# A change to a kernel

A Trainium2 kernel in raw Bass. Each change is traced through the code before it is run; then its result is given, and at the end why.

## The inputs

From the reference program:

~~~python
D_MODEL = 1024
BATCH = 1
SEQ = 512
DEPTH = 2
N_MIXERS = 2
N_META = 16
EXPAND = 2
E_POOL = EXPAND * D_MODEL
POOL_WINDOWS = (2, 4, 8, 16)
N_POOL_GROUPS = len(POOL_WINDOWS)
POOL_GROUP_DIM = E_POOL // N_POOL_GROUPS
E_HGRN = EXPAND * D_MODEL
HGRN_HEAD_DIM = 128
N_HGRN_HEADS = E_HGRN // HGRN_HEAD_DIM
CHUNK = 64
PAD_FRONT = (-N_META) % CHUNK
N_POOL_LAYERS = (DEPTH + 1) // 2
N_HGRN_LAYERS = DEPTH // 2
EPS = 1e-6
N_Q_HEADS = 8
N_KV_HEADS = 2
HEAD_DIM = 64
ATTN_WIDTH = N_Q_HEADS * HEAD_DIM
KV_WIDTH = N_KV_HEADS * HEAD_DIM
WINDOW = 128
ATTN_BLOCK = 128
GMLP_GROUPS = 4
GMLP_GROUP_DIM = 128
GMLP_WIDTH = GMLP_GROUPS * GMLP_GROUP_DIM
CHUNK_2 = 128
SPLITS = (ATTN_WIDTH, KV_WIDTH, KV_WIDTH, ATTN_WIDTH,
          GMLP_WIDTH, GMLP_WIDTH, GMLP_WIDTH, D_MODEL, D_MODEL)
IN_WIDTH = sum(SPLITS)
ALPHA = (2 * DEPTH) ** 0.25
BETA = (8 * DEPTH) ** -0.25
LN_EPS = 1e-5
_drawn_inputs = setup_inputs
def setup_inputs(seed=0):
    out = dict(first_inputs(seed))
    for name, value in second_inputs(seed + 1).items():
        if name != "x":
            out[name + "_2"] = value
    return out
def setup_inputs(seed=0):
    import zlib
    import numpy as np
    out = dict(_drawn_inputs(seed))
    spreads = {}
    factors = {'b_in_2': 8.0,
     'attn_sinks_2': 200.0,
     'gmlp_ln_g_2': 53.878,
     'gmlp_ln_b_2': 50.789,
     'w_spatial_2': 3.029,
     'b_spatial_2': 53.983,
     'b_out_2': 2.807,
     'w_branch_attn_2': 4.01}
    for name, (base, spread) in spreads.items():
        noise = np.random.default_rng([zlib.crc32(name.encode()), seed]).standard_normal(out[name].shape)
        drawn = base * np.exp(spread * noise) if base else spread * noise
        out[name] = __import__('jax').numpy.asarray(drawn.astype(out[name].dtype))
    for name, factor in factors.items():
        out[name] = (out[name] * factor).astype(out[name].dtype)
    return out
~~~

## The kernel

This version passes the check below. Parts that the changes do not touch are left out, as marked.

~~~python
from contextlib import ExitStack
import concourse.bass as bass
from concourse import mybir
F32 = mybir.dt.float32
F32R = mybir.dt.float32r
I32 = mybir.dt.int32
ALU = mybir.AluOpType
ACT = mybir.ActivationFunctionType
AX_X = mybir.AxisListType.X
P = 128
D = 1024
KT = D // P
META = 16
SEQ = 512
T = META + SEQ
TH = T // 2
NG = 4
GT = 4
E = 2048
NH = E // P
CH = SEQ // P
LEVELS = 7
EPS = 1e-6
LN_EPS = 1e-5
DEPTH = 2
# ... lines 26 to 36 left out
NW0, NW1, FNW, PSC, ONW, LBA, LBB, N_V1 = 0, 8, 16, 24, 40, 56, 72, 88
# ... lines 38 to 56 left out
    for stage, count in (("q", 4), ("k", 1), ("v", 1), ("za", 4), ("u", 4)):
# ... lines 58 to 67 left out
A_PLAN = plan_a()
C_PLAN, C_PIECES, C_UNITS = plan_c()
A_ITERS, A_PIECES, A_UNITS = 2, 28, len(A_PLAN)
PAIR_UNITS = [("f", 0), ("f", 1), ("q", 0), ("q", 1), ("i", 0), ("i", 1), ("g", 0), ("g", 1)]
OUT_UNITS = 8
C_STEPS = C_UNITS + 2
PA, UA = 0, KT
PB, UB = PA + A_ITERS * A_PIECES, UA + A_ITERS * A_UNITS
B_PIECES, B_STEPS = 20, 24
PC, UC = PB + NG * B_PIECES, UB + NG * B_STEPS
def program(nc, a, out):
    with ExitStack() as ctx:
        def sb(name, shape, dt=F32, where=ctx):
            return where.enter_context(nc.sbuf_tensor(name, shape, dt))
        def sem(name):
            return ctx.enter_context(nc.semaphore(name))
        acc = [ctx.enter_context(nc.psum_tensor(f"acc{s}", [P, 2, 512], F32)) for s in range(2)]
        aux = ctx.enter_context(nc.psum_tensor("aux", [P, 2, 512], F32))
        aux2 = ctx.enter_context(nc.psum_tensor("aux2", [P, 2, 512], F32))
        h = sb("h", [P, KT, T])
        xhi = sb("xhi", [P, KT, T], F32R)
        xlo = sb("xlo", [P, KT, T], F32R)
# ... lines 90 to 93 left out
        vec1 = sb("vec1", [P, N_V1])
        vec2 = sb("vec2", [P, N_V2])
        ones_d = sb("ones_d", [P, P])
        sq = [sb(f"sq{s}", [P, T]) for s in range(2)]
        rstd = sb("rstd", [P, T])
        xn = [sb(f"xn{s}", [P, T]) for s in range(2)]
# ... lines 100 to 102 left out
        with ExitStack() as in_a:
            xt = sb("xt", [P, CH, D], where=in_a)
            mt = sb("mt", [META, D], where=in_a)
# ... lines 106 to 108 left out
            vpad = [sb(f"vpad{s}", [P, META + T], where=in_a) for s in range(2)]
# ... lines 110 to 113 left out
            sga = [sb(f"sga{s}", [P, T], where=in_a) for s in range(2)]
            ga = sb("ga", [P, GT, T], where=in_a)
# ... lines 116 to 119 left out
        with ExitStack() as in_b:
# ... lines 121 to 124 left out
            qb = heads("qb", [P, SEQ])
            ib = heads("ib", [P, T])
            gb = heads("gb", [P, SEQ])
            tb = [{m: sb(f"tb{m}_{x}", [P, T // m if m <= META else SEQ // m], where=in_b)
                   for m in (2, 4, 8, 16, 32, 64, 128)} for x in range(2)]
            sgb = [sb(f"sgb{x}", [P, T], where=in_b) for x in range(2)]
            snb = [sb(f"snb{x}", [P, T], where=in_b) for x in range(2)]
# ... lines 132 to 182 left out
        hi_ready, lo_ready, lin_done = sem("hi_ready"), sem("lo_ready"), sem("lin_done")
        acc_done = [sem(f"acc_done{s}") for s in range(2)]
        const_landed, x_landed = sem("const_landed"), sem("x_landed")
        c_landed, mask_landed = sem("c_landed"), sem("mask_landed")
        ones_ready, pads_ready = sem("ones_ready"), sem("pads_ready")
        vec_full, vec_ready = sem("vec_full"), sem("vec_ready")
        lb_step, lb_exp = sem("lb_step"), sem("lb_exp")
        sq_ready, sq_used, ms_ready = sem("sq_ready"), sem("sq_used"), sem("ms_ready")
        rstd_ready, xn_ready = sem("rstd_ready"), sem("xn_ready")
# ... lines 192 to 201 stand in the diff
        kv_full, st_ready = sem("kv_full"), sem("st_ready")
        o_full, o2_ready, on_ready = sem("o_full"), sem("o2_ready"), sem("on_ready")
        ot_turned, hm_ready, hr_ready = sem("ot_turned"), sem("hm_ready"), sem("hr_ready")
        zb_ready, zbhi_ready, zblo_ready = sem("zb_ready"), sem("zbhi_ready"), sem("zblo_ready")
# ... lines 206 to 209 left out
        asc_full, asc_ready, arow = sem("asc_full"), sem("asc_ready"), sem("arow")
        aexp, aprob = sem("aexp"), sem("aprob")
        apt_full, apt_ready, ao_full = sem("apt_full"), sem("apt_ready"), sem("ao_full")
        ya_ready, yahi_ready, yalo_ready = sem("ya_ready"), sem("yahi_ready"), sem("yalo_ready")
        vgb_ready, vgg_ready, vgn, vgr_ready = (sem("vgb_ready"), sem("vgg_ready"), sem("vgn"),
                                                sem("vgr_ready"))
        mix_full, yg_step = sem("mix_full"), sem("yg_step")
# ... lines 217 to 221 left out
        passed = {"sp": sem("passed_sp"), "pool": sem("passed_pool"), "dve": sem("passed_dve")}
# ... lines 223 to 234 left out
        def split_hi(act, kind, m, before, landed, freed):
            act.wait_ge(raw_landed[(m // 2) % RAW], landed)
            if freed is not None:
                act.wait_ge(lin_done, freed)
            act.activation(piece(whi, kind, m), raw_view(kind, m), ACT.Copy).then_inc(hi_ready, 1)
# ... lines 240 to 243 left out
        def landed_ab(before, m):
            return before * 4 + 16 * (m // 4 + 1)
# ... lines 246 to 249 left out
        def unit(pe, slot, kind, m, half, K, rhs, tokens, k_wait=None, mid=None):
# ... lines 251 to 253 left out
            for n, (bank, t0, w) in enumerate(parts):
# ... lines 255 to 261 left out
                if mid is not None and n == 0 and tokens == T:
                    mid()
            mm.then_inc(lin_done, 1)
        def of_x(k, t0, w):
            return xhi[:, k, t0:t0 + w], xlo[:, k, t0:t0 + w]
        def acc_all(slot):
# ... lines 268 to 286 stand in the diff
                pe.wait_ge(sq_ready, 8 * v + k + 1)
                for bank, t0, w in parts:
                    mm = pe.matmul(aux[:, bank, 0:w], ones_d[:, :], sq[k % 2][:, t0:t0 + w],
                                   start=(k == 0), stop=(k == KT - 1))
                mm.then_inc(sq_used, 1)
        def inverse_vector(dve, v, src, dst, eps, tokens):
            dve.tensor_scalar(dst, src, eps, None, ALU.add).then_inc(ms_ready, 1)
# ... lines 294 to 320 stand in the diff
        def h_after_out(step0, unit0):
            return lambda eng, k: eng.wait_ge(acc_done[k % 2], unit0 // 2 + k // 2 + 1)
        def q_after(pair, level, x):
            return pair * 2 * (LEVELS + 1) + 2 * level + x + 1
        def k_after(pair, level, x, blocks=False):
# ... lines 326 to 344 left out
        def b_tensor_step(pe, s, pair, par):
            for x in range(2):
                big, small = aux2[:, x, :], aux[:, x, :]
                if s == 0:
                    pe.wait_ge(on_ready, 1 + 2 * pair)
                    pe.wait_ge(zb_ready, 1 + 2 * pair)
                    for c in range(CH):
                        pe.transpose(big[:, P * c:P * c + P],
                                     ib[par][x][:, META + P * c:META + P * c + P], ident[:, :])
                    pe.transpose(small[0:META, 0:P], ib[par][x][:, 0:META], ident[:, :]).then_inc(vt_full, 1)
                elif s <= LEVELS + 1:
# ... lines 356 to 361 stand in the diff
                        if level > 1:
                            pe.wait_ge(k_step, k_after(pair, level - 1, x))
                        pe.wait_ge(sc_done, 16 * pair + 2 * (level - 1) + x + 1)
                    m = 2 ** (level - 1) if level else None
                    for c in range(CH):
                        keys = kb[par][x][:, META + P * c:META + P * c + P]
                        q = qb[par][x][:, P * c:P * c + P]
                        if level == 0:
                            dst = small[:, P * c:P * c + P]
                        else:
                            q = second_halves(q, m)
                            dst = small[:, 64 * c:64 * c + 64].rearrange("p (b m) -> p b m", m=m)
# ... lines 374 to 405 left out
        def b_vector_step(dve, s, pair, par):
            if 1 <= s <= LEVELS + 1:
                level = s - 1
                for x in range(2):
# ... lines 410 to 427 left out
                    dst = ab[x][:, :, :].rearrange("p c (b two m) -> p c b two m", two=2, m=m)[:, :, :, 1, :]
# ... lines 429 to 431 left out
            elif s == LEVELS + 3:
                for x in range(2):
# ... lines 434 to 436 left out
                    dve.tensor_copy(st[x][:, 0, :], aux[:, x, 0:P]).then_inc(st_ready, 1)
                    for c in range(CH - 1):
                        dve.wait_ge(st_ready, 8 * pair + 4 * x + c + 1)
                        dve.scalar_tensor_tensor(out=st[x][:, c + 1, :], in0=st[x][:, c, :],
                                                 scalar=tb[x][128][:, c:c + 1],
                                                 in1=aux[:, x, P * (c + 1):P * (c + 2)],
                                                 op0=ALU.mult, op1=ALU.add).then_inc(st_ready, 1)
            elif s == LEVELS + 4:
                dve.wait_ge(o2_ready, 2 * pair + 2)
                dve.tensor_scalar(om[:, 8:16], om[:, 0:8], 1.0 / P, EPS, ALU.mult, ALU.add)\
                   .then_inc(hm_ready, 1)
                dve.wait_ge(hm_ready, 2 * pair + 1)
                dve.reciprocal(om[:, 16:24], om[:, 8:16]).then_inc(hm_ready, 1)
# ... lines 450 to 455 stand in the diff
                       .then_inc(zb_ready, 1)
                for x in range(2):
                    dve.wait_ge(zbhi_ready, 2 * pair + x + 1)
                    dve.tensor_tensor(zlob[:, 2 * par + x, :], og[x][:, :], zhib[:, 2 * par + x, :],
                                      ALU.subtract).then_inc(zblo_ready, 1)
        def b_scalar_step(act, s, pair, par):
            if s == 0:
                for x in range(2):
                    act.wait_ge(vt_full, 2 * pair + x + 1)
                    act.activation(vt[x][:, :, :], aux2[:, x, :].rearrange("p (c d) -> p c d", c=CH),
                                   ACT.Copy).then_inc(vt_ready, 1)
                    act.activation(vtm[x][:, :], aux[0:META, x, 0:P], ACT.Copy).then_inc(vt_ready, 1)
# ... lines 468 to 473 left out
            elif s == LEVELS + 4:
# ... lines 475 to 483 left out
                for x in range(2):
                    for c in range(CH):
                        r = CH * x + c
                        done = act.activation(xn[x][:, P * c:P * c + P], aux2[:, x, P * c:P * c + P], ACT.Copy,
                                              scale=om[:, 24 + r:25 + r])
                    done.then_inc(on_ready, 1)
            elif s == LEVELS + 5:
                for x in range(2):
                    act.wait_ge(zb_ready, 1 + 2 * pair + x + 1)
                    act.activation(zhib[:, 2 * par + x, :], og[x][:, :], ACT.Copy).then_inc(zbhi_ready, 1)
        def pair_units(i, part):
            if part == "first":
# ... lines 496 to 501 stand in the diff
        STEP_OF = {}
        FREED = {}
# ... lines 504 to 515 left out
        for stage, index, kind, m, half, u in C_PLAN:
# ... lines 517 to 520 left out
        def c_slots():
            att = pv = 0
            order = []
            for entry in C_PLAN:
                stage, index, kind, m, half, u = entry
                for q in range(4 if kind == "vg" else 1):
                    side = []
# ... lines 528 to 557 left out
        def _(sp):
            def const(dst, src):
                sp.dma_start(dst, src).then_inc(const_landed, 16)
# ... lines 561 to 566 left out
            const(rows2[BIN:BOUT, :], a["b_in_2"].rearrange("l (k p) -> (l k) p", p=P))
            const(rows2[BOUT:LNG, :], a["b_out_2"].rearrange("l (k p) -> (l k) p", p=P))
# ... lines 569 to 577 stand in the diff
                    g = 2 * i + gg
                    srcs = [("k8", w_in_a[:, :, bass.ds(512 * g + 256 * c, 256)]) for c in range(2)]
                    srcs += [("k8", w_in_a[:, :, bass.ds(E + 512 * g + 256 * c, 256)]) for c in range(2)]
                    srcs += [("k4", w_grp[:, bass.ds(GT * g, GT), :])]
                    srcs += [("k4", w_out_a[:, bass.ds(GT * g, GT), 512 * c:512 * c + 512]) for c in range(2)]
# ... lines 583 to 603 left out
            with sp.Fori(0, DEPTH) as i:
                before = PC + C_PIECES * i
                chunks = []
                for stage, index, kind, m, half, u in C_PLAN:
# ... lines 608 to 615 left out
                    elif kind == "k4":
                        src = w_bra if stage == "bra" else w_brg
# ... lines 618 to 630 left out
        def _(pool):
# ... lines 632 to 657 left out
            with pool.Fori(0, DEPTH) as i:
# ... lines 659 to 674 left out
                wait_apart(pool, "pool", (acc_done[0], c_done(i, 4)))
# ... lines 676 to 680 left out
        def _(pe):
# ... lines 682 to 684 left out
            pe.wait_ge(x_landed, 16 * (CH + 1))
            for k in range(KT):
                pe.wait_ge(acc_done[k % 2], k // 2)
                for c in range(CH):
                    pe.transpose(acc[k % 2][:, 0, P * c:P * c + P], xt[:, c, P * k:P * k + P], ident[:, :])
                pe.transpose(acc[k % 2][:, 1, 0:META], mt[:, P * k:P * k + P], ident[0:META, 0:META])\
                  .then_inc(lin_done, 1)
            pe.wait_ge(ones_ready, 1)
            norm_tensor(pe, 0, T)
            with pe.Fori(0, A_ITERS) as i:
                for u, (gg, stage, n, kind, m, half) in enumerate(A_PLAN):
                    G = 2 * i + gg
                    pe.wait_ge(acc_done[u % 2], UA // 2 + (A_UNITS // 2) * i + u // 2)
                    pe.wait_ge(lo_ready, PA + A_PIECES * i + m + 1 + CREDIT)
                    if stage == "grp":
                        rhs = lambda k, t0, w: (uhi[:, k, t0:t0 + w], ulo[:, k, t0:t0 + w])
                        k_wait = (lambda k: pe.wait_ge(ulo_ready, 4 * G + k + 1)) if n == 0 else None
                    elif stage == "out":
                        rhs = lambda k, t0, w: (zhia[:, k, t0:t0 + w], zloa[:, k, t0:t0 + w])
                        k_wait = (lambda k: pe.wait_ge(zalo_ready, 4 * G + k + 1)) if n == 0 else None
# ... lines 705 to 711 stand in the diff
                def side():
                    nonlocal slot
                    if process is not None and 1 <= slot <= STEPS:
# ... lines 715 to 729 stand in the diff
                    pe.wait_ge(acc_done[n % 2], u0h + n // 2)
                    pe.wait_ge(lo_ready, p0 + n // 2 + 1 + CREDIT)
                    unit(pe, n % 2, "k4", n // 2, n % 2, GT, z, SEQ,
                         (lambda k: pe.wait_ge(zblo_ready, 4 * g + k + 1)) if n == 0 else None)
            b_pair(None, "first", None)
# ... lines 735 to 805 left out
            with pe.Fori(0, DEPTH) as i:
                for (stage, index, kind, m, half, u), q, side in C_ORDER:
# ... lines 808 to 810 left out
                    if stage == "vg":
# ... lines 812 to 814 left out
                        for c in range(CH):
                            for kk in range(2):
                                k, t0 = 2 * q + kk, META + P * c
# ... lines 818 to 821 left out
                    else:
# ... lines 823 to 832 left out
                        else:
                            rhs = of_x
                            if u == 0:
                                k_wait = lambda k: pe.wait_ge(xlo_ready, 16 + 8 * i + k + 1)
                        unit(pe, u % 2, kind, m, half, GT if kind == "k4" else KT, rhs, SEQ, k_wait)
                        if stage == "wo" and index:
                            mean_part(i, index - 1)
                    for what, n in side:
                        side_tensor(i, what, n)
                mean_part(i, KT - 1)
                for k in range(KT):
# ... lines 844 to 850 stand in the diff
                    mm = pe.transpose(acc[c % 2][:, k // 4, P * (k % 4):P * (k % 4) + P],
                                      h[:, k, META + P * c:META + P * c + P], ident[:, :])
                mm.then_inc(ot_full, 1)
        @block.scalar
# ... lines 855 to 870 stand in the diff
                freed = [max(n + 1 for n, e in enumerate(A_PLAN) if e[4] == f) for f in range(A_PIECES)]
                at = freed[m - PIECES] if m >= PIECES else m - PIECES + 1
                split_hi(act, kinds[m], m, None, 4 * PA + 4 * A_PIECES * i + 16 * (m // 4 + 1),
                         UA + A_UNITS * i + at)
            def u_hi(G, n):
                act.wait_ge(win_step, 1 + 24 * G + 6 * n + 6)
                act.activation(uhi[:, n, :], pu[n % 2][:, :], ACT.Copy).then_inc(uhi_ready, 1)
            with act.Fori(0, A_ITERS) as i:
                for u, (gg, stage, n, kind, m, half) in enumerate(A_PLAN):
# ... lines 880 to 894 stand in the diff
                    if stage == "v" and n or stage == "gate" and n == 0:
                        u_hi(G, (n - 1) % 4)
# ... lines 897 to 908 stand in the diff
                    if process is not None and 1 <= slot <= STEPS:
                        b_scalar_step(act, slot - 1, *process)
# ... lines 911 to 929 stand in the diff
            def b_out_splits(u0, p0, ahead):
                for n in range(1, OUT_UNITS, 2):
                    m = n // 2 + AHEAD
                    if m < 4 or ahead:
                        act.wait_ge(lin_done, u0 + n + 1)
# ... lines 935 to 937 left out
            with act.Fori(0, NG - 1) as i:
                b_pair(i, "odd", (2 * i, 0), "k8")
                b_pair(i, "even", (2 * i + 1, 1), "k4")
                b_out_splits(UB + 24 + B_STEPS * i, PB + 24 + B_PIECES * i, True)
            b_pair(NG - 1, "odd", (2 * (NG - 1), 0), "k4")
# ... lines 943 to 950 stand in the diff
                split_hi(act, C_KIND[m], m, None, landed, freed)
            def att_scalar(i, s):
# ... lines 953 to 962 left out
            def att_scalar_turned(i, s):
                if 1 <= s <= len(ATT):
                    b = ATT[s - 1][1]
                    act.wait_ge(apt_full, 16 * i + s)
                    z, first = (s - 1) % 2, (0 if b else 1)
# ... lines 968 to 974 left out
            with act.Fori(0, DEPTH) as i:
# ... lines 976 to 979 left out
                for (stage, index, kind, m, half, u), q, side in C_ORDER:
# ... lines 981 to 1022 left out
                    for what, s in side:
                        if what == "att":
                            att_scalar_turned(i, s)
                        elif what == "vtc":
                            act.wait_ge(vtc_full, i + 1)
                            act.activation(vtc[:, :, :], aux2[:, 0, :].rearrange("p (c d) -> p c d", c=CH),
                                           ACT.Copy).then_inc(vtc_ready, 1)
                        elif what == "mix":
                            act.wait_ge(yg_step, 1 + 12 * i + 3 * s + 3)
                            act.activation(ygh[:, s, :], xn[s % 2][:, 0:SEQ], ACT.Copy).then_inc(yghi_ready, 1)
# ... lines 1033 to 1035 left out
                    if stage == "brg":
                        act.wait_ge(m_ready, 8 * i + index + 1)
                        act.activation(mhi[:, index, :], gac[:, n, :], ACT.Copy).then_inc(mhi_ready, 1)
                for k in range(KT):
                    act.wait_ge(xc_ready, 8 * i + k + 1)
                    if k >= 2:
                        act.wait_ge(sq_used, 24 + 8 * i + k - 1)
                    act.activation(sq[k % 2][:, 0:SEQ], h[:, k, META:T], ACT.Square).then_inc(sq_ready, 1)
# ... lines 1044 to 1050 stand in the diff
                if c >= 2:
                    act.wait_ge(out_sent[c % 2], 16 * (c // 2))
                act.activation(outt[:, c % 2, 0:512], acc[c % 2][:, 0, :], ACT.Copy).then_inc(ot_ready, 1)
# ... lines 1054 to 1060 stand in the diff
            dve.tensor_copy(vec1[:, :], aux2[:, 0, 0:N_V1]).then_inc(vec_ready, 1)
            dve.wait_ge(vec_full, 2)
            dve.tensor_copy(vec2[:, :], aux2[:, 1, 0:N_V2]).then_inc(vec_ready, 1)
            dve.wait_ge(vec_ready, 2)
            for l in range(DEPTH):
                dve.tensor_scalar(qbias[:, 4 * l:4 * l + 4], vec2[:, NIN2 * l:NIN2 * l + 4], ATT_SCALE, None,
                                  ALU.mult).then_inc(vec_ready, 1)
# ... lines 1068 to 1070 left out
            dve.tensor_tensor(lbt[:, 1, :], l0, lbt[:, 0, :], ALU.subtract).then_inc(lb_step, 1)
            dve.tensor_tensor(lbt[:, 2, :], l1, lbt[:, 0, :], ALU.subtract).then_inc(lb_step, 1)
# ... lines 1073 to 1077 left out
            dve.tensor_tensor(lbt[:, 0, :], lbt[:, 3, :], lbt[:, 6, :], ALU.mult).then_inc(lb_step, 1)
            dve.tensor_tensor(lbt[:, 1, :], lbt[:, 4, :], lbt[:, 6, :], ALU.mult).then_inc(lb_step, 1)
            dve.wait_ge(lb_step, 7)
            dve.tensor_tensor(lbt[:, 2, :], lbt[:, 0, :], lbt[:, 1, :], ALU.add).then_inc(lb_step, 1)
            dve.wait_ge(lb_step, 8)
# ... lines 1083 to 1103 stand in the diff
                            return buf[:, META - by:META - by + T]
                        if n:
                            dve.wait_ge(win_step, 1 + w0)
                        dve.tensor_tensor(shifted(spad[0], 0), shifted(v, 1), shifted(v, 0), ALU.add)\
                           .then_inc(win_step, 1)
                        for j, by in enumerate((2, 4, 8)):
                            dve.wait_ge(win_step, 1 + w0 + j + 1)
                            src, dst = spad[j % 2], spad[1 - j % 2]
                            dve.scalar_tensor_tensor(out=shifted(dst, 0), in0=shifted(src, by), scalar=coef(j),
                                                     in1=shifted(src, 0), op0=ALU.mult, op1=ALU.add)\
                               .then_inc(win_step, 1)
                        dve.wait_ge(win_step, 1 + w0 + 4)
                        dve.tensor_tensor(spad[1][:, META:2 * META], spad[1][:, META:2 * META],
                                          pool_c[:, bass.ds(G, 1), 4:20].rearrange("p g c -> p (g c)"),
                                          ALU.mult).then_inc(win_step, 1)
                        dve.wait_ge(win_step, 1 + w0 + 5)
                        if n >= 2:
                            dve.wait_ge(ulo_ready, 4 * G + n - 1)
                        dve.scalar_tensor_tensor(out=pu[slot][:, :], in0=shifted(spad[1], 0), scalar=coef(3),
# ... lines 1123 to 1133 stand in the diff
                                                 scalar=vec1[:, bass.ds(PSC + GT * G + n, 1)],
                                                 in1=halves(ga[:, n, :]), op0=ALU.mult, op1=ALU.mult)\
                           .then_inc(acc_done[slot], 1)
                    else:
                        dve.wait_ge(lin_done, UA + A_UNITS * i + u + 1)
                        dve.tensor_tensor(halves(h[:, n, :]), acc_all(slot), halves(h[:, n, :]), ALU.add)\
                           .then_inc(acc_done[slot], 1)
                    if kind == "k8" or half == 1:
                        split_lo(dve, A_KINDS[m + AHEAD], m + AHEAD, PA + A_PIECES * i)
                    if stage == "v" and n or stage == "gate" and n == 0:
                        u_lo(G, (n - 1) % 4)
                    if stage == "grp":
# ... lines 1146 to 1152 stand in the diff
                slot = 0
                def side():
                    nonlocal slot
# ... lines 1156 to 1187 stand in the diff
                    dve.tensor_tensor(h[:, n, META:T], acc[n % 2][:, 0, :], h[:, n, META:T], ALU.add)\
                       .then_inc(acc_done[n % 2], 1)
                    m = n // 2 + AHEAD
                    if n % 2 and (m < 4 or ahead):
                        split_lo_at(p0, m, "k4" if m < 4 else "k8")
# ... lines 1193 to 1195 left out
            with dve.Fori(0, NG - 1) as i:
                b_pair(i, "odd", (2 * i, 0), "k8")
                b_pair(i, "even", (2 * i + 1, 1), "k4")
                b_out(UB + 24 + B_STEPS * i, PB + 24 + B_PIECES * i, True)
            b_pair(NG - 1, "odd", (2 * (NG - 1), 0), "k4")
# ... lines 1201 to 1207 stand in the diff
                    p, b = ATT[s]
                    lo, z = (0 if b else P), s % 2
                    dve.wait_ge(asc_full, base + s + 1)
                    for x in range(2):
                        dve.scalar_tensor_tensor(out=sc[z][:, x, lo:], in0=nd[:, lo:], scalar=SLOPES[2 * p + x],
                                                 in1=aux[:, 0, 2 * P * x + lo:2 * P * (x + 1)],
                                                 op0=ALU.mult, op1=ALU.add).then_inc(asc_ready, 1)
                    dve.wait_ge(asc_ready, 1 + 2 * (base + s) + 2)
# ... lines 1216 to 1220 left out
                    dve.tensor_scalar(sm[z][:, 2, :], sm[z][:, 1, :], -1.0, None, ALU.mult).then_inc(arow, 1)
                    dve.tensor_tensor(sm[z][:, 3, :], sink, sm[z][:, 1, :], ALU.subtract).then_inc(arow, 1)
# ... lines 1223 to 1243 left out
            def mix_vector(i, g):
                y, w0 = xn[g % 2][:, 0:SEQ], 12 * i + 3 * g
# ... lines 1246 to 1255 left out
            def vg_norm(i):
                w0 = 22 * i
# ... lines 1258 to 1389 left out
~~~

## The check

Each version is built for the chip and then run in the instruction-level simulator with its race detector on. The run must end, and the outputs must be finite and agree with the reference within bounds. A version can fail by a data race, a semaphore race, a deadlock, NaN or inf, wrong values, a read of memory that it has not written, or a refusal by the build. The simulator fills memory that was never written with NaN and refuses most reads of bytes that still belong to an earlier tile.

## Change 1, to the kernel above

~~~diff
--- before.py
+++ after.py
@@ -192,10 +192,11 @@
         xhi_ready, xlo_ready = sem("xhi_ready"), sem("xlo_ready")
         win_step = sem("win_step")
         uhi_ready, ulo_ready = sem("uhi_ready"), sem("ulo_ready")
-        siga_ready = sem("siga_ready")
+        siga_ready, ga_ready = sem("siga_ready"), sem("ga_ready")
         zahi_ready, zalo_ready = sem("zahi_ready"), sem("zalo_ready")
         a_zero = sem("a_zero")
         sgb_ready, f_ready, k_ready = sem("sgb_ready"), sem("f_ready"), sem("k_ready")
+        snb_ready, qg_ready = sem("snb_ready"), sem("qg_ready")
         vt_full, vt_ready = sem("vt_full"), sem("vt_ready")
         sc_full, sc_done, q_step, k_step = sem("sc_full"), sem("sc_done"), sem("q_step"), sem("k_step")
         kt_full, kt_ready = sem("kt_full"), sem("kt_ready")
@@ -268,19 +269,31 @@
             return acc[slot][:, :, 0:TH]
         def halves(ap):
             return ap.rearrange("p (b t) -> p b t", b=2)
-        def norm_scalar(act, v, tokens, h_ready, final=False):
-            t0 = T - tokens
+        def norm_scalar(act, v, tokens, h_ready):
             for k in range(KT):
                 h_ready(act, k)
-                if k >= 2:
-                    act.wait_ge(sq_used, 8 * v + k - 1)
-                act.activation(sq[k % 2][:, 0:tokens], h[:, k, t0:T], ACT.Square).then_inc(sq_ready, 1)
+                square(act, v, k, T - tokens)
+            root(act, v, tokens)
+            for k in range(KT):
+                act.wait_ge(xn_ready, k + 1)
+                act.activation(xhi[:, k, T - tokens:T], h[:, k, T - tokens:T], ACT.Copy).then_inc(xhi_ready, 1)
+        def weighted_hi(act, v, k, wcol):
+            act.activation(xhi[:, k, :], h[:, k, :], ACT.Copy, scale=vec1[:, wcol + k:wcol + k + 1])\
+               .then_inc(xhi_ready, 1)
+        def weighted_lo(dve, v, k, wcol):
+            dve.wait_ge(xhi_ready, 8 * v + k + 1)
+            dve.scalar_tensor_tensor(out=xlo[:, k, :], in0=h[:, k, :], scalar=vec1[:, wcol + k:wcol + k + 1],
+                                     in1=xhi[:, k, :], op0=ALU.mult, op1=ALU.subtract).then_inc(xlo_ready, 1)
+        def square(act, v, k, t0):
+            if k >= 2:
+                act.wait_ge(sq_used, 8 * v + k - 1)
+            act.activation(sq[k % 2][:, 0:T - t0], h[:, k, t0:T], ACT.Square).then_inc(sq_ready, 1)
+        def root(act, v, tokens):
             act.wait_ge(ms_ready, 2 * v + 2)
             act.activation(rstd[:, 0:tokens], rstd[:, 0:tokens], ACT.Sqrt).then_inc(rstd_ready, 1)
-            for k in range(KT):
-                src = h[:, k, t0:T] if final else xn[k % 2][:, 0:tokens]
-                act.wait_ge(xn_ready, 8 * v + k + 1)
-                act.activation(xhi[:, k, t0:T], src, ACT.Copy).then_inc(xhi_ready, 1)
+        def weighted_inverse(dve, v):
+            dve.wait_ge(sq_used, 8 * v + 8)
+            inverse_vector(dve, v, aux[:, :, 0:TH], halves(rstd[:, :]), EPS, T)
         def norm_tensor(pe, v, tokens):
             parts = [(1, 0, SEQ)] if tokens == SEQ else [(0, 0, TH), (1, TH, TH)]
             for k in range(KT):
@@ -294,27 +307,20 @@
             dve.wait_ge(ms_ready, 2 * v + 1)
             dve.reciprocal(rstd[:, 0:tokens], rstd[:, 0:tokens]).then_inc(ms_ready, 1)
             dve.wait_ge(rstd_ready, v + 1)
-        def norm_vector(dve, v, tokens, wcol, final=False):
+        def norm_vector(dve, v, tokens, wcol):
             t0 = T - tokens
             dve.wait_ge(sq_used, 8 * v + 8)
-            if tokens == SEQ:
-                inverse_vector(dve, v, aux[:, 1, :], rstd[:, 0:SEQ], EPS, tokens)
-            else:
-                inverse_vector(dve, v, aux[:, :, 0:TH], halves(rstd[:, :]), EPS, tokens)
+            inverse_vector(dve, v, aux[:, 1, :], rstd[:, 0:SEQ], EPS, tokens)
             def scale(k):
-                if k >= 2 and not final:
-                    dve.wait_ge(xlo_ready, 8 * v + k - 1)
-                dst = h[:, k, t0:T] if final else xn[k % 2][:, 0:tokens]
-                dve.scalar_tensor_tensor(out=dst, in0=h[:, k, t0:T], scalar=vec1[:, wcol + k:wcol + k + 1],
+                dve.scalar_tensor_tensor(out=h[:, k, t0:T], in0=h[:, k, t0:T], scalar=vec1[:, wcol + k:wcol + k + 1],
                                          in1=rstd[:, 0:tokens], op0=ALU.mult, op1=ALU.mult)\
                    .then_inc(xn_ready, 1)
             scale(0)
             for k in range(KT):
                 if k + 1 < KT:
                     scale(k + 1)
-                src = h[:, k, t0:T] if final else xn[k % 2][:, 0:tokens]
                 dve.wait_ge(xhi_ready, 8 * v + k + 1)
-                dve.tensor_tensor(xlo[:, k, t0:T], src, xhi[:, k, t0:T], ALU.subtract)\
+                dve.tensor_tensor(xlo[:, k, t0:T], h[:, k, t0:T], xhi[:, k, t0:T], ALU.subtract)\
                    .then_inc(xlo_ready, 1)
         def x_wait(pe, v):
             return lambda k: pe.wait_ge(xlo_ready, 8 * v + k + 1)
@@ -356,6 +362,7 @@
                     level = s - 1
                     if level == 0:
                         pe.wait_ge(k_ready, 1 + 2 * pair + x + 1)
+                        pe.wait_ge(qg_ready, 2 + 4 * pair + x + 1)
                         pe.wait_ge(vt_ready, 4 * pair + 2 * x + 2)
                     else:
                         pe.wait_ge(q_step, q_after(pair, level - 1, x))
@@ -450,6 +457,7 @@
             elif s == LEVELS + 5:
                 for x in range(2):
                     dve.wait_ge(ot_turned, 2 * pair + x + 1)
+                    dve.wait_ge(qg_ready, 2 + 4 * pair + 2 + x + 1)
                     dve.scalar_tensor_tensor(out=og[x][:, :], in0=aux[:, x, :],
                                              scalar=vec1[:, bass.ds(ONW + 2 * pair + x, 1)],
                                              in1=gb[par][x][:, :], op0=ALU.mult, op1=ALU.mult)\
@@ -496,6 +504,10 @@
                 return 0, UB, PB
             k = 0 if part == "odd" else 1
             return 2 * i + 1 + k, UB + 8 + 8 * k + B_STEPS * i, PB + 8 + 8 * k + B_PIECES * i
+        def pair_half(part, i):
+            if part == "first":
+                return UB // 2
+            return UB // 2 + (4 if part == "odd" else 8) + (B_STEPS // 2) * i
         def c_base(i):
             return UC + C_STEPS * i
         ATT = [(p, b) for p in range(4) for b in range(CH)]
@@ -569,9 +581,6 @@
             const(rows2[LNG:LNB, :], a["ln_g_2"].rearrange("l (k p) -> (l k) p", p=P))
             const(rows2[LNB:N_V2, :], a["ln_b_2"].rearrange("l (k p) -> (l k) p", p=P))
             const(pool_c[:, :, :], a["c_pool"])
-            for c in range(CH):
-                sp.dma_start(xt[:, c, :], a["x"][0][P * c:P * c + P, :]).then_inc(x_landed, 16)
-            sp.dma_start(mt[:, :], a["meta_tokens"]).then_inc(x_landed, 16)
             with sp.Fori(0, A_ITERS) as i:
                 n = 0
                 for gg in range(2):
@@ -705,7 +714,6 @@
                     else:
                         rhs, k_wait = of_x, (x_wait(pe, 0) if u == 0 else None)
                     unit(pe, u % 2, kind, m, half, KT if kind == "k8" else GT, rhs, T, k_wait)
-            norm_tensor(pe, 1, T)
             def b_pair(i, part, process):
                 pair, u0, p0 = pair_units(i, part)
                 slot = 0
@@ -715,15 +723,13 @@
                         b_tensor_step(pe, slot - 1, *process)
                     slot += 1
                 for j, (what, x) in enumerate(PAIR_UNITS):
-                    pe.wait_ge(acc_done[x], u0_half(part, i) + j // 2)
+                    pe.wait_ge(acc_done[x], pair_half(part, i) + j // 2)
                     pe.wait_ge(lo_ready, p0 + j + 1 + CREDIT)
                     unit(pe, x, "k8", j, 0, KT, of_x, T if what in "fi" else SEQ,
                          x_wait(pe, 1) if part == "first" and j == 0 else None, side)
                     side()
-            def u0_half(part, i):
-                if part == "first":
-                    return UB // 2
-                return UB // 2 + (4 if part == "odd" else 8) + (B_STEPS // 2) * i
+                    if part == "first" and j == 0:
+                        norm_tensor(pe, 1, T)
             def b_out(g, u0h, p0):
                 z = lambda k, t0, w: (zhib[:, k, :], zlob[:, k, :])
                 for n in range(OUT_UNITS):
@@ -844,7 +850,7 @@
                     pe.wait_ge(sq_ready, 24 + 8 * i + k + 1)
                     pe.matmul(aux[:, 0, :], ones_d[:, :], sq[k % 2][:, 0:SEQ], start=(k == 0),
                               stop=(k == KT - 1)).then_inc(sq_used, 1)
-            pe.wait_ge(xn_ready, 24 + 8 * DEPTH)
+            pe.wait_ge(xn_ready, 8 + 8 * DEPTH)
             for c in range(CH):
                 pe.wait_ge(ot_ready, max(0, 2 * (c - 1)))
                 for k in range(KT):
@@ -855,16 +861,18 @@
         def _(act):
             act.sem_inc(apt_ready, 1)
             act.sem_inc(on_ready, 1)
+            for c in range(CH):
+                act.dma_start(xt[:, c, :], a["x"][0][P * c:P * c + P, :]).then_inc(x_landed, 16)
+            act.dma_start(mt[:, :], a["meta_tokens"]).then_inc(x_landed, 16)
             act.wait_ge(lb_step, 3)
             act.activation(lbt[:, 3:5, :], lbt[:, 1:3, :], ACT.Exp).then_inc(lb_exp, 1)
             for k in range(KT):
-                act.wait_ge(lin_done, k + 1)
-                act.activation(h[:, k, META:T], acc[k % 2][:, 0, :], ACT.Copy)
-                act.activation(h[:, k, 0:META], acc[k % 2][:, 1, 0:META], ACT.Copy)\
-                   .then_inc(acc_done[k % 2], 1)
-            norm_scalar(act, 0, T, lambda e, k: e.wait_ge(acc_done[k % 2], k // 2 + 1))
+                act.wait_ge(acc_done[k % 2], k // 2 + 1)
+                weighted_hi(act, 0, k, NW0)
+                square(act, 0, k, 0)
+            root(act, 0, T)
             for m in range(AHEAD):
-                split_hi(act, "k8", m, PA, landed_ab(PA, m), None)
+                split_hi(act, "k8", m, PA, 16 * (m // 4 + 1), None)
             def a_split(i, m):
                 m += AHEAD
                 kinds = (["k8"] * 8 + ["k4"] * 6) * 2 + ["k8"] * AHEAD
@@ -880,15 +888,11 @@
                     G, slot = 2 * i + gg, u % 2
                     if stage != "out":
                         act.wait_ge(lin_done, UA + A_UNITS * i + u + 1)
-                    if stage == "v":
-                        act.wait_ge(win_step, 1 + 24 * G + 6 * max(n - 1, 0))
-                        if n == 0:
-                            act.wait_ge(pads_ready, 4)
-                        act.activation(halves(vpad[slot][:, META:META + T]), acc_all(slot), ACT.Copy)\
-                           .then_inc(acc_done[slot], 1)
-                    elif stage == "gate":
-                        act.activation(halves(sga[slot][:, :]), acc_all(slot), ACT.Sigmoid)\
-                           .then_inc(siga_ready, 1)
+                    if stage == "gate":
+                        act.wait_ge(acc_done[slot], UA // 2 + (A_UNITS // 2) * i + u // 2 + 1)
+                        if n >= 2:
+                            act.wait_ge(ga_ready, 4 * G + n - 1)
+                        act.activation(sga[slot][:, :], ga[:, n, :], ACT.Sigmoid).then_inc(siga_ready, 1)
                     last_of_piece = kind == "k8" or half == 1
                     if last_of_piece:
                         a_split(i, m)
@@ -897,12 +901,18 @@
                     if stage == "grp":
                         act.wait_ge(acc_done[slot], UA // 2 + (A_UNITS // 2) * i + u // 2 + 1)
                         act.activation(zhia[:, n, :], pz[slot][:, :], ACT.Copy).then_inc(zahi_ready, 1)
-            norm_scalar(act, 1, T, lambda e, k: e.wait_ge(acc_done[k % 2], UB // 2 - 4 + k // 2 + 1))
+            for k in range(KT):
+                act.wait_ge(acc_done[k % 2], UB // 2 - 4 + k // 2 + 1)
+                weighted_hi(act, 1, k, NW1)
+            for k in range(KT):
+                square(act, 1, k, 0)
+            root(act, 1, T)
             B_KINDS = ["k8"] * 16 + ["k4"] * 4
             def b_split(p0, m, kind, freed):
                 split_hi(act, kind, m % 4, None, 4 * p0 + 16 * (m // 4 + 1), freed)
             def b_pair(i, part, process, after):
                 pair, u0, p0 = pair_units(i, part)
+                par = int(part == "odd")
                 slot = 0
                 def side():
                     nonlocal slot
@@ -911,19 +921,20 @@
                     slot += 1
                 for j, (what, x) in enumerate(PAIR_UNITS):
                     side()
-                    act.wait_ge(lin_done, u0 + j + 1)
+                    if what != "i":
+                        act.wait_ge(acc_done[x], pair_half(part, i) + j // 2 + 1)
                     if what == "f":
+                        act.wait_ge(qg_ready, 4 * pair + x + 1)
                         act.wait_ge(k_ready, 1 + 2 * pair)
-                        act.activation(halves(sgb[x][:, :]), acc_all(x), ACT.Sigmoid).then_inc(sgb_ready, 1)
-                        act.activation(halves(snb[x][:, :]), acc_all(x), ACT.Sigmoid, scale=-1.0)\
-                           .then_inc(acc_done[x], 1)
-                    elif what == "i":
-                        act.activation(halves(ib[part == "odd"][x][:, :]), acc_all(x), ACT.Copy)\
-                           .then_inc(acc_done[x], 1)
-                    else:
-                        if what == "q":
-                            act.wait_ge(f_ready, 2 * pair + x + 1)
-                        act.activation(sgb[x][:, 0:SEQ], acc[x][:, 0, :], ACT.Sigmoid).then_inc(sgb_ready, 1)
+                        act.activation(sgb[x][:, :], snb[x][:, :], ACT.Sigmoid).then_inc(sgb_ready, 1)
+                        act.activation(snb[x][:, :], snb[x][:, :], ACT.Sigmoid, scale=-1.0)\
+                           .then_inc(snb_ready, 1)
+                    elif what == "q":
+                        act.wait_ge(f_ready, 2 * pair + x + 1)
+                        act.activation(sgb[x][:, 0:SEQ], qb[par][x][:, :], ACT.Sigmoid).then_inc(sgb_ready, 1)
+                    elif what == "g":
+                        act.wait_ge(qg_ready, 2 + 4 * pair + x + 1)
+                        act.activation(sgb[x][:, 0:SEQ], gb[par][x][:, :], ACT.Sigmoid).then_inc(sgb_ready, 1)
                     m = j + AHEAD
                     b_split(p0, m, "k8" if m < 8 else after, u0 + m - 3)
                     side()
@@ -943,8 +954,7 @@
             for s in range(STEPS):
                 b_scalar_step(act, s, 2 * NG - 1, 1)
             b_out_splits(UB + 16 + B_STEPS * (NG - 1), PB + 16 + B_PIECES * (NG - 1), False)
-            norm_scalar(act, 2, SEQ, lambda e, k: e.wait_ge(acc_done[k % 2], UC // 2 - 4 + k // 2 + 1),
-                        final=True)
+            norm_scalar(act, 2, SEQ, lambda e, k: e.wait_ge(acc_done[k % 2], UC // 2 - 4 + k // 2 + 1))
             def c_split(i, m):
                 landed = 4 * PC + 16 * (m // 4 + 1) + (16 * 14 if (m // 2) % 2 == 0 else 16 * 13) * i
                 freed = c_base(i) + (FREED[m - PIECES] if m >= PIECES else 0)
@@ -1044,7 +1054,7 @@
                 act.wait_ge(ms_ready, 6 + 2 * i + 2)
                 act.activation(rstd[:, 0:SEQ], rstd[:, 0:SEQ], ACT.Sqrt).then_inc(rstd_ready, 1)
                 for k in range(KT):
-                    act.wait_ge(xn_ready, 24 + 8 * i + k + 1)
+                    act.wait_ge(xn_ready, 8 + 8 * i + k + 1)
                     act.activation(xhi[:, k, META:T], h[:, k, META:T], ACT.Copy).then_inc(xhi_ready, 1)
             for c in range(CH):
                 act.wait_ge(ot_full, c + 1)
@@ -1054,7 +1064,8 @@
                 act.activation(outt[:, c % 2, 512:1024], acc[c % 2][:, 1, :], ACT.Copy).then_inc(ot_ready, 1)
         @block.vector
         def _(dve):
-            for counted in (zb_ready, asc_ready, ya_ready, yg_step, k_ready, win_step):
+            for counted in (zb_ready, asc_ready, ya_ready, yg_step, k_ready, win_step,
+                            qg_ready, qg_ready):
                 dve.sem_inc(counted, 1)
             dve.memset(lbt[:, 7, :], 0.0).then_inc(lo_ready, CREDIT)
             dve.wait_ge(vec_full, 1)
@@ -1083,21 +1094,38 @@
             dve.tensor_tensor(lb[:, :], lbt[:, 2, :], lbt[:, 0, :], ALU.subtract).then_inc(lb_step, 1)
             dve.wait_ge(lb_step, 9)
             dve.tensor_scalar(oml[:, :], lb[:, :], -1.0, 1.0, ALU.mult, ALU.add).then_inc(lb_step, 1)
-            norm_vector(dve, 0, T, NW0)
+            for k in range(KT):
+                dve.wait_ge(lin_done, k + 1)
+                dve.tensor_copy(h[:, k, META:T], acc[k % 2][:, 0, :])
+                dve.tensor_copy(h[:, k, 0:META], acc[k % 2][:, 1, 0:META]).then_inc(acc_done[k % 2], 1)
+                if k:
+                    weighted_lo(dve, 0, k - 1, NW0)
+            weighted_lo(dve, 0, KT - 1, NW0)
+            weighted_inverse(dve, 0)
             for m in range(AHEAD):
                 split_lo(dve, "k8", m, PA)
             def u_lo(G, n):
                 dve.wait_ge(uhi_ready, 4 * G + n + 1)
                 dve.tensor_tensor(ulo[:, n, :], pu[n % 2][:, :], uhi[:, n, :], ALU.subtract)\
                    .then_inc(ulo_ready, 1)
+            def silu_a(G, n):
+                dve.wait_ge(siga_ready, 4 * G + n + 1)
+                dve.tensor_tensor(ga[:, n, :], ga[:, n, :], sga[n % 2][:, :], ALU.mult).then_inc(ga_ready, 1)
             A_KINDS = (["k8"] * 8 + ["k4"] * 6) * 2 + ["k8"] * AHEAD
             with dve.Fori(0, A_ITERS) as i:
                 for u, (gg, stage, n, kind, m, half) in enumerate(A_PLAN):
                     G, slot = 2 * i + gg, u % 2
                     done = UA // 2 + (A_UNITS // 2) * i + u // 2 + 1
+                    if stage != "out":
+                        dve.wait_ge(lin_done, UA + A_UNITS * i + u + 1)
                     if stage == "v":
+                        v, w0 = vpad[slot], 24 * G + 6 * n
+                        if n == 0:
+                            dve.wait_ge(pads_ready, 4)
+                        dve.wait_ge(win_step, 1 + w0 - 6 * min(n, 1))
+                        dve.tensor_tensor(halves(v[:, META:META + T]), acc_all(slot), halves(rstd[:, :]),
+                                          ALU.mult).then_inc(acc_done[slot], 1)
                         dve.wait_ge(acc_done[slot], done)
-                        v, w0 = vpad[slot], 24 * G + 6 * n
                         def coef(j):
                             return pool_c[:, bass.ds(G, 1), j:j + 1].rearrange("p g c -> p (g c)")
                         def shifted(buf, by):
@@ -1123,11 +1151,14 @@
                                                  in1=shifted(v, 0), op0=ALU.mult, op1=ALU.subtract)\
                            .then_inc(win_step, 1)
                     elif stage == "gate":
-                        dve.wait_ge(siga_ready, 4 * G + n + 1)
-                        dve.tensor_tensor(halves(ga[:, n, :]), acc_all(slot), halves(sga[slot][:, :]),
+                        dve.tensor_tensor(halves(ga[:, n, :]), acc_all(slot), halves(rstd[:, :]),
                                           ALU.mult).then_inc(acc_done[slot], 1)
+                        if n:
+                            silu_a(G, n - 1)
                     elif stage == "grp":
-                        dve.wait_ge(lin_done, UA + A_UNITS * i + u + 1)
+                        if n == 0:
+                            silu_a(G, GT - 1)
+                        dve.wait_ge(ga_ready, 4 * G + n + 1)
                         if n >= 2:
                             dve.wait_ge(zalo_ready, 4 * G + n - 1)
                         dve.scalar_tensor_tensor(out=halves(pz[slot][:, :]), in0=acc_all(slot),
@@ -1146,7 +1177,9 @@
                         dve.wait_ge(zahi_ready, 4 * G + n + 1)
                         dve.tensor_tensor(zloa[:, n, :], pz[slot][:, :], zhia[:, n, :], ALU.subtract)\
                            .then_inc(zalo_ready, 1)
-            norm_vector(dve, 1, T, NW1)
+            for k in range(KT):
+                weighted_lo(dve, 1, k, NW1)
+            weighted_inverse(dve, 1)
             def b_pair(i, part, process, after):
                 pair, u0, p0 = pair_units(i, part)
                 par = int(part == "odd")
@@ -1156,32 +1189,44 @@
                     if process is not None and 1 <= slot <= STEPS:
                         b_vector_step(dve, slot - 1, *process)
                     slot += 1
-                for j, (what, x) in enumerate(PAIR_UNITS):
-                    side()
+                def finish(j):
+                    what, x = PAIR_UNITS[j]
                     col = bass.ds(2 * pair + x, 1)
                     if what == "f":
                         dve.wait_ge(sgb_ready, 6 * pair + x + 1)
                         dve.tensor_scalar(fb[par][x][:, :], sgb[x][:, :], oml[:, col], lb[:, col],
                                           ALU.mult, ALU.add).then_inc(f_ready, 1)
-                        dve.wait_ge(acc_done[x], pair_half(part, i) + j // 2 + 1)
+                        dve.wait_ge(snb_ready, 2 * pair + x + 1)
                         dve.tensor_scalar(kb[par][x][:, :], snb[x][:, :], oml[:, col], None, ALU.mult)\
                            .then_inc(k_ready, 1)
                     elif what in "qg":
                         dve.wait_ge(sgb_ready, 6 * pair + (3 if what == "q" else 5) + x)
                         dst = (qb if what == "q" else gb)[par][x]
-                        dve.tensor_tensor(dst[:, :], acc[x][:, 0, :], sgb[x][:, 0:SEQ], ALU.mult)\
+                        dve.tensor_tensor(dst[:, :], dst[:, :], sgb[x][:, 0:SEQ], ALU.mult)\
+                           .then_inc(qg_ready, 1)
+                for j, (what, x) in enumerate(PAIR_UNITS):
+                    side()
+                    dve.wait_ge(lin_done, u0 + j + 1)
+                    if what in "fi":
+                        dst = (snb if what == "f" else ib[par])[x]
+                        if what == "f":
+                            dve.wait_ge(k_ready, 1 + 2 * pair)
+                        dve.tensor_tensor(halves(dst[:, :]), acc_all(x), halves(rstd[:, :]), ALU.mult)\
                            .then_inc(acc_done[x], 1)
+                    else:
+                        dst = (qb if what == "q" else gb)[par][x]
+                        dve.tensor_tensor(dst[:, :], acc[x][:, 0, :], rstd[:, META:T], ALU.mult)\
+                           .then_inc(acc_done[x], 1)
+                    if j:
+                        finish(j - 1)
                     m = j + AHEAD
                     split_lo_at(p0, m, "k8" if m < 8 else after)
                     side()
+                finish(7)
             def split_lo_at(p0, m, kind):
                 dve.wait_ge(hi_ready, p0 + m + 1)
                 dve.tensor_tensor(piece(wlo, kind, m), raw_view(kind, m), piece(whi, kind, m),
                                   ALU.subtract).then_inc(lo_ready, 1)
-            def pair_half(part, i):
-                if part == "first":
-                    return UB // 2
-                return UB // 2 + (4 if part == "odd" else 8) + (B_STEPS // 2) * i
             def b_out(u0, p0, ahead):
                 for n in range(OUT_UNITS):
                     dve.wait_ge(lin_done, u0 + n + 1)
@@ -1201,7 +1246,7 @@
             for s in range(STEPS):
                 b_vector_step(dve, s, 2 * NG - 1, 1)
             b_out(UB + 16 + B_STEPS * (NG - 1), PB + 16 + B_PIECES * (NG - 1), False)
-            norm_vector(dve, 2, SEQ, FNW, final=True)
+            norm_vector(dve, 2, SEQ, FNW)
             def att_vector(i, s):
                 base = 16 * i
                 if s < len(ATT):
~~~

### Trace

**Step 1. The hunks in order.**
- Semaphores: adds `ga_ready`, `snb_ready`, `qg_ready`.
- Norm helpers: `norm_scalar` and `norm_vector` shrink to the in-place form. New `weighted_hi`, `weighted_lo`, `square`, `root`, `weighted_inverse` touch `xhi`, `xlo`, `h`, `sq`, `rstd`, `aux`, `vec1`.
- `b_tensor_step` and `b_vector_step`: each gains a `qg_ready` wait.
- `pair_half` moves to the shared part.
- sp: the loads of `xt` and `mt` go away. Scalar issues them on the same `x_landed`.
- pe: `norm_tensor(pe, 1, T)` moves behind the first B unit. `u0_half` becomes `pair_half`. The final `xn_ready` wait changes from 24 to 8 plus 8*DEPTH.
- Scalar start: the copies of `acc` into `h` leave scalar. Its loop is now wait, `weighted_hi`, `square`, followed by `root`.
- Scalar phase A: the `v` copy is gone, and the sigmoid reads `ga`. Norm 1 becomes two loops. B sigmoids read SBUF. C counts on `xn_ready` shift by 16.
- Vector: `qg_ready` is seeded with 2. Vector copies `acc` into `h` and interleaves `weighted_lo`. `v`, `gate`, `f`, `i`, `q`, `g` are multiplied by `rstd` on leaving PSUM. `silu_a` and `finish` run one unit late.

**Step 2. Input loads.** PE waits `x_landed` at `16 * (CH + 1)` = 80. Scalar issues 4 loads of `xt` and one of `mt`, each adding 16, so the total is 80. The wait asks for the full total, so partial completions cannot satisfy it. Scalar issues them before its first blocking wait, `lb_step` 3, so this closes.

**Step 3. What orders the startup on the three engines?**
PE, unchanged: for k in 0..7, `pe.wait_ge(acc_done[k % 2], k // 2)`, five transposes into `acc[k % 2]`, `lin_done` +1. Only after k = 7 come `ones_ready` and `norm_tensor(pe, 0, T)`, whose closing matmuls do `mm.then_inc(sq_used, 1)`.
Vector, new: for each k, wait `lin_done` k+1, two `tensor_copy` into `h[:, k]`, `acc_done[k % 2]` +1. Then `if k: weighted_lo(dve, 0, k - 1, NW0)`, which waits `xhi_ready` at (k-1)+1 = k.
Scalar, new: for each k, wait `acc_done[k % 2]` at k//2+1, `weighted_hi` (`xhi_ready` +1), then `square(act, 0, k, 0)`, which for k >= 2 waits `sq_used` at k-1.

**Step 4. First trips by hand.**
- k = 0: PE fills slot 0 and `lin_done` is 1. Vector copies, so `acc_done[0]` is 1. Scalar writes `xhi` 0 (`xhi_ready` 1) and squares 0 into `sq[0]`.
- k = 1: `acc_done[1]` reaches 1. Vector runs `weighted_lo` 0, which needs `xhi_ready` 1. Scalar takes `xhi_ready` to 2 and squares 1 into `sq[1]`.
- k = 2: `acc_done[0]` is 2. Vector's lo 1 needs 2, which is met. Scalar takes `xhi_ready` to 3, then `square` 2 waits `sq_used` >= 1.

**Step 5. Who can raise `sq_used` here?** The printed increments are in `norm_tensor` and in the C loop, both on PE and both after the transposes. No seed for it appears in the printed `sem_inc` lines of vector or scalar. A seed would also upset `weighted_inverse`, which takes `sq_used` >= 8v + 8 as proof that all eight sums are in `aux`. So scalar is parked until PE leaves its transpose loop.

**Step 6. Can PE leave the transpose loop with scalar parked and `xhi_ready` at 3?**
- k = 3: PE needs `acc_done[1]` >= 1, met. Vector copies (`acc_done[1]` = 2), and lo 2 needs `xhi_ready` 3, met.
- k = 4: PE needs `acc_done[0]` >= 2, met. Vector copies (`acc_done[0]` = 3), then lo 3 waits `xhi_ready` >= 4. That increment belongs to `weighted_hi` 3, which sits behind `square` 2 on scalar. Vector stops.
- k = 5: PE needs `acc_done[1]` >= 2, met. It transposes, and `lin_done` becomes 6.
- k = 6: PE needs `acc_done[0]` >= 3, met, and `lin_done` becomes 7.
- k = 7: PE needs `acc_done[1]` >= 3. Only the copies of k = 1 and k = 3 have raised it, so it is 2. The third increment comes from vector's copy of k = 5, behind lo 3. PE stops.

**Step 7. Is the cycle closed?** PE waits on vector's copy of k = 5. Vector waits on scalar's `weighted_hi` 3. Scalar waits on PE's first `sq_used`, which lies behind PE's k = 7. A later entry on an engine's stream does not pass its wait: the Trainium skill, in "PSUM — Partial Sum Buffer", describes scalar and vector queues as strict FIFO and matmuls as starting in program order. PE's reordering covers only weight loads and does not make the `norm_tensor` matmuls overtake k = 7. The slack is two `acc` slots and two `sq` slots, and eight chunks are too many for it. No timing changes the counts.

**Step 8. Did the old order have this cycle?** Scalar previously ran all eight copies from `acc` to `h` in one loop with no `sq_used` wait, and `norm_scalar` began afterwards. PE could finish k = 7 first. Merging `square` into the loop that vector's `weighted_lo` depends on is what ties the knot.

**Step 9. Norm 1, for comparison.** Scalar runs eight `weighted_hi` first, then the squares. Vector's eight `weighted_lo` need only `xhi_ready` 9..16. PE runs unit 0 on `xlo_ready` and then `norm_tensor`. Vector's `weighted_inverse` waits `sq_used` 16, and scalar's `root` waits `ms_ready` 4. That chain runs forward. `xhi` is rewritten only after out-unit `acc_done`, which follows every A unit reading it.

**Step 10. Remaining places, briefly.**
- `xn_ready` is now raised only by norm 2 (1..8) and C, so `k + 1` and `8 + 8 * i + k + 1` match.
- `qg_ready` has seed 2 plus 4 per pair. `f` waits 4*pair + x + 1, level 0 waits 2 + 4*pair + x + 1, and the gate product waits 2 + 4*pair + 2 + x + 1. These agree with q0, q1, g0, g1 in order.
- `weighted_hi` uses a [P,1] scale with Copy in SBUF, which is a legal form. `vec1` was written before vector's first `acc_done` increment.
- `rstd` is rewritten by vector after its own last phase A read.

**Step 11. Weighing.** The startup cycle is met before phase A and holds on every schedule. The other places traced close. The forecast is a hang: PE at transpose k = 7, vector at `xhi_ready` 4, scalar at `sq_used` 1. Pool's left-out lines are the only place where an unseen seed could hide, and the meaning of the `sq_used` counts argues against one.

Verdict before the run: it deadlocks (chance of passing: 3 in 100).

### Result

The version deadlocked.

~~~text
DeadlockException: Deadlock detected!
simulate(): machine quiescent with 41 timeline(s) still parked — deadlock:
  core 0 I-611: parked on SemWait { wait: SyncWait { sync_type: semaphore, id: 123, ant_name: Some("xlo_ready"), wait_mode: sem_ge_imm, wait_value: Some(16), wait_reg: None }, receive_overhead_ns: 35 }
  core 0 I-7292: parked on SemWait { wait: SyncWait { sync_type: semaphore, id: 118, ant_name: Some("sq_used"), wait_mode: sem_ge_imm, wait_value: Some(1), wait_reg: None }, receive_overhead_ns: 8 }
[cut]
~~~

## Trying a fix

Steps 3 to 7 found this fault. The second printed line, `sq_used` at 1, is scalar's wait in `square(act, 0, 2, 0)`. The first, `xlo_ready` at 16, likely belongs to a left-out engine line; the list is cut. All `weighted_hi` calls must precede the squares.

~~~diff
--- before.py
+++ after.py
@@ -870,4 +870,5 @@
                 act.wait_ge(acc_done[k % 2], k // 2 + 1)
                 weighted_hi(act, 0, k, NW0)
+            for k in range(KT):
                 square(act, 0, k, 0)
             root(act, 0, T)
~~~

Eight `weighted_hi` calls now need only vector's copies, so `xhi_ready` reaches 8, vector copies every chunk and PE reaches `norm_tensor` before a square needs `sq_used`. No count or buffer changes, and norm 1 already has this form. The traced counts of `ga_ready`, `snb_ready` and `qg_ready` agree. The remaining risk is a left-out pool wait that relied on the old meaning of `acc_done`, now raised before `q` and `g` are finished. Chance of passing: 82 in 100.

The patched version passed the check.

The pass bears out the reordering in the simulator; the patched version was not run on a chip. The patch cures the fault and keeps the change, but gives up the overlap of the early squares with PE's transposes. "All `weighted_hi` calls must precede the squares" asks too much: vector's copy of chunk 5 needs only `weighted_hi` 3 ahead of square 2. "The traced counts of `ga_ready`, `snb_ready` and `qg_ready` agree" claims too much as well: step 10 counts only `qg_ready`. The check asked for no other mend.

## Why change 1 failed

The deciding rule is that a wait in one engine's stream blocks everything behind it. It comes from the code and the FIFO account in the Trainium skill's "PSUM — Partial Sum Buffer". Before the change, scalar finished all eight copies into `h` with no wait on PE's sums, so the transpose loop could always end. The same waits would hang a chip (not run).

The trace in hindsight. The forecast was right, and steps 5 to 7, which decided it, hold. The run shows scalar's wait; where vector and PE stop is recounted from the code.

Step 11 is false in "Pool's left-out lines are the only place where an unseen seed could hide": lines of PE's block before `pe.wait_ge(x_landed, 16 * (CH + 1))`, and some of vector's and sp's, are also left out. The hang settles that no such seed took effect. The patched version's pass supports steps 9 and 10 in the simulator.

To carry over. When work is merged into a loop that another engine's copies depend on, count the buffer slots for every trip. Where the increment awaited inside the loop comes only after the partner engine's whole loop, check that the partner can finish its loop while this wait still stands.
